# Two-layer block: convolution, attention, FFN and routed experts with adaptive norms

A Trainium2 kernel in Tile, and a series of changes to it. Each change is traced through the code, then its result is given.

The kernel runs a 256-token, 1024-wide block through a gated depthwise convolution, feed-forward, attention and eight routed experts, each modulated by rows computed from `c`. Most weights arrive by DMA into `raw` tiles and are split into a rounded part and a remainder, so that `mm3` forms a product from three matmuls. The 31 convolution taps are shared among VectorE, a ScalarE and GpSimd pair, and TensorE with diagonal matrices `dg`. Tiles of one tag share a fixed number of slots: `mm` has three PSUM banks, `acc` four, `side` one, `cd` four SBUF slots and `row` two. The framework derives the semaphores from reads and writes, and releases a slot when every access to its tile has finished.

## The inputs

The reference program's inputs, by name, type and shape:

~~~text
x: float32 [1, 256, 1024]
c: float32 [1, 1024]
ada_w: float32 [2, 1024, 6144]
ada_b: float32 [2, 6144]
ln_g: float32 [2, 2, 1024]
ln_b: float32 [2, 2, 1024]
conv_in_w: float32 [1, 1024, 2048]
conv_in_b: float32 [1, 2048]
conv_dw_w: float32 [1, 31, 1024]
conv_dw_b: float32 [1, 1024]
conv_norm_g: float32 [1, 1024]
conv_norm_b: float32 [1, 1024]
conv_out_w: float32 [1, 1024, 1024]
conv_out_b: float32 [1, 1024]
kv_ada_w: float32 [1024, 2048]
kv_ada_b: float32 [2048]
w_kv: float32 [1024, 2048]
w_q: float32 [1, 1024, 1024]
w_o: float32 [1, 1024, 1024]
ffn_w13: float32 [1, 1024, 5632]
ffn_w2: float32 [1, 2816, 1024]
router_w: float32 [1, 1024, 8]
router_b: float32 [1, 8]
moe_w13: float32 [1, 8, 1024, 7168]
moe_w2: float32 [1, 8, 3584, 1024]
~~~

## The kernel

This version passes the check below. Parts that the changes do not touch are left out, as marked.

~~~python
import math
from contextlib import ExitStack
import numpy as np
import concourse.bass as bass
import concourse.tile as tile
from concourse import mybir
from concourse.masks import make_identity
from concourse._compat import with_exitstack
F32 = mybir.dt.float32
F32R = mybir.dt.float32r
I32 = mybir.dt.int32
U32 = mybir.dt.uint32
AF = mybir.ActivationFunctionType
ALU = mybir.AluOpType
AX = mybir.AxisListType
P = 128
D = 1024
KB = D // P
S = 256
NT = S // P
CK = 31
H = 16
DH = 64
FF = 2816
NE = 8
FE = 3584
CAP = 128
ALPHA = (2.0 * 2) ** 0.25
EPS = 1e-5
SLOPES = [2.0 ** (-8.0 * (h + 1) / H) for h in range(H)]
MASKED = 2.56e32
_INS = ["x", "c", "ada_w", "ada_b", "ln_g", "ln_b", "conv_in_w", "conv_in_b", "conv_dw_w", "conv_dw_b",
        "conv_norm_g", "conv_norm_b", "conv_out_w", "conv_out_b", "kv_ada_w", "kv_ada_b", "w_kv", "w_q",
        "w_o", "ffn_w13", "ffn_w2", "router_w", "router_b", "moe_w13", "moe_w2"]
CONV_VECTOR = (((0, 0, CK), (2, 0, CK)), ((4, 0, CK), (5, 14, CK), (7, 24, CK)))
FIRST = 2
LN_ADD = ((1, 1),)
CONV_POOL = ((1, 0, CK), (3, 0, CK), (5, 0, 14))
CONV_TENSOR = ((6, 0, CK), (7, 0, 24))
@with_exitstack
def build(ctx: ExitStack, tc: tile.TileContext, a: dict, dbg: dict | None = None):
    nc = tc.nc
    cpool = ctx.enter_context(tc.tile_pool(name="cpool", bufs=1))
    wraw = ctx.enter_context(tc.tile_pool(name="wraw", bufs=6))
    wsp = ctx.enter_context(tc.tile_pool(name="wsp", bufs=3))
    act = ctx.enter_context(tc.tile_pool(name="act", bufs=1))
    tmp = ctx.enter_context(tc.tile_pool(name="tmp", bufs=2))
    small = ctx.enter_context(tc.tile_pool(name="small", bufs=2))
    psum = ctx.enter_context(tc.tile_pool(name="psum", bufs=4, space=bass.MemoryType.PSUM))
    def dump(name, ap):
        if dbg is not None and name in dbg:
            nc.sync.dma_start(dbg[name], ap)
    def after(*ins):
        stack = ExitStack()
        for i in ins:
            stack.enter_context(tc.issue_after(i.ins))
        return stack
    def mmps(name):
        return psum.tile([P, 512], F32, tag="mm", name=name, bufs=3)
    def accps(name):
        return psum.tile([P, 512], F32, tag="acc", name=name)
    def sideps(name):
        return psum.tile([P, 512], F32, tag="side", name=name, bufs=1)
    crows = small.tile([KB, P], F32, tag="crows", name="crows", bufs=1)
    nc.sync.dma_start(crows[:], a["c"][0].rearrange("(k p) -> k p", p=P))
    dwrows = tmp.tile([124, 2, P], F32, tag="g32", name="dwrows")
    nc.scalar.dma_start(dwrows[:], a["conv_dw_w"][0].rearrange("j (k p) -> (j k) p", p=P)
                        .rearrange("(u r) p -> r u p", u=2))
    ident = cpool.tile([P, P], F32, name="ident")
    make_identity(nc, ident)
    ones = cpool.tile([P, P], F32, name="ones")
    nc.gpsimd.memset(ones[:], 1.0)
    eps = cpool.tile([P, 1], F32, name="eps")
# ... lines 74 to 76 left out
    cact = cpool.tile([P, KB], F32, name="cact")
    nc.scalar.activation(cact[:], ps[:, :KB], AF.Sigmoid)
    nc.vector.tensor_tensor(cact[:], cact[:], ps[:, :KB], op=ALU.mult)
    crep = cpool.tile([P, KB, 32], F32, name="crep")
    nc.vector.tensor_copy(crep[:], cact[:, :, None].to_broadcast([P, KB, 32]))
    rows = tmp.tile([104, P], F32, tag="h32", name="rows")
# ... lines 83 to 89 left out
    dwT = cpool.tile([P, CK * KB], F32, name="dwT")
# ... lines 91 to 94 left out
    C_IN_B, C_DW_B, C_NG, C_NB, C_LNG, C_LNB = 0, 16, 24, 32, 40, 72
    xtm = act.tile([P, NT, D], F32, tag="xtm", name="xtm")
    def columns():
        cols = cpool.tile([P, 104], F32, name="cols")
        ps = mmps("ps_cols")
        nc.tensor.transpose(ps[:, :104], rows[:], ident[:104, :104])
        nc.vector.tensor_copy(cols[:], ps[:, :104])
        return cols
    spare = {"cout1": ("ab", 2), "cout2": ("ab", 2), "cout3": ("big0", 1), "e2_0_256": ("cd", 4), "eu0_1024_0": ("cd", 4), "eu0_1024_1": ("xtm", 1)}
    def load(src, shape, name, parts=1):
        if name in spare:
            tag, bufs = spare.pop(name)
            t = act.tile([P] + list(shape), F32, tag=tag, name=name, bufs=bufs)
        else:
            t = wraw.tile([P] + list(shape), F32, tag="raw", name=name)
        n = shape[0] // parts
        for i in range(parts):
            last_load[:] = [nc.sync.dma_start(t[:, i * n:(i + 1) * n], src[:, i * n:(i + 1) * n])]
        return t
    last_load = []
    last_split, last_mm, last_norm, last_gt = [], [], [], []
    def split(raw, shape, name, spare=False, parts=1, gates=(), sub=None):
        if spare:
            hi, lo = [act.tile([P] + list(shape), F32R, tag="cd", name=f"{name}_{u}", bufs=4) for u in "hl"]
        else:
            hi = wsp.tile([P] + list(shape), F32R, tag="whi", name=name + "_h")
            lo = wsp.tile([P] + list(shape), F32R, tag="wlo", name=name + "_l")
        n = shape[0] // parts
        for i in range(parts):
            ks = slice(i * n, (i + 1) * n)
            with after(*(gates[i] if gates else ())):
                ia = nc.scalar.activation(hi[:, ks], raw[:, ks], AF.Copy)
                iv = (sub or nc.vector).tensor_tensor(lo[:, ks], raw[:, ks], hi[:, ks].bitcast(F32), op=ALU.subtract)
        last_split[:] = [ia, iv]
        return hi, lo
    def wtile(src, shape, name, spare=False, parts=1, gates=()):
        return split(load(src, shape, name, 1 if gates else parts), shape, name, spare, parts, gates)
    def mm3(out, l, r, start, stop):
        (lh, ll), (rh, rl) = l, r
        nc.tensor.matmul(out, lh, rh, start=start, stop=False)
        nc.tensor.matmul(out, ll, rh, start=False, stop=False)
        return nc.tensor.matmul(out, lh, rl, start=False, stop=stop)
    class Ada:
        def __init__(self, w, b, name):
            self.w, self.b, self.name, self.k, self.raw, self.sum = w, b, name, [0, 0], {}, {}
            self.ps = sideps(name + "_ps")
        def fetch(self, h, n=KB // 2):
            for q in range(self.k[h], min(KB // 2, self.k[h] + n)):
                if (h, q) not in self.raw:
                    self.raw[h, q] = load(self.w[q * 2 * P:(q + 1) * 2 * P, h * D:(h + 1) * D]
                                          .rearrange("(j p) n -> p j n", p=P), [2, D], f"{self.name}_w{h}{q}",
                                              2 if (self.name, q) == ("e00", 3) else 1)
        def step(self, h, n=KB // 2):
            self.fetch(h, n)
            for q in range(self.k[h], min(KB // 2, self.k[h] + n)):
                raw = self.raw.pop((h, q))
                for j in range(2):
                    for g in range(4):
                        nc.tensor.matmul(self.ps[32 * g:32 * g + 32, h * 256:(h + 1) * 256], crep[:, 2 * q + j, :],
                                         raw[:, j, g * 256:(g + 1) * 256], start=(q == 0 and j == 0),
                                         stop=(q == KB // 2 - 1 and j == 1))
            self.k[h] = min(KB // 2, self.k[h] + n)
        def vstep(self, h, n=KB // 2):
            self.fetch(h, n)
            for q in range(self.k[h], min(KB // 2, self.k[h] + n)):
                raw = self.raw.pop((h, q))
                for j in range(2):
                    w, c = raw[:, j, :], cact[:, 2 * q + j:2 * q + j + 1]
                    if h not in self.sum:
                        self.sum[h] = tmp.tile([P, D], F32, tag="gm", name=f"{self.name}_s{h}"), q
# ... lines 165 to 169 left out
        def done(self, h):
            self.step(h)
            if h in self.sum:
                s, q = self.sum.pop(h)
                for g in range(4):
                    nc.tensor.matmul(self.ps[32 * g:32 * g + 32, h * 256:(h + 1) * 256], ones[:, :32],
                                     s[:, g * 256:(g + 1) * 256], start=(q == 0), stop=True)
            bias = tmp.tile([P, 256], F32, tag="adab", name=f"{self.name}_b{h}", bufs=2)
            nc.sync.dma_start(bias[:], self.b[h * D:(h + 1) * D].rearrange("(g n) -> g n", g=4)[:, None, :]
                              .to_broadcast([4, 32, 256]))
            e = small.tile([P, 256], F32, tag="adae", name=f"{self.name}_e{h}", bufs=2)
            nc.vector.tensor_tensor(e[:], self.ps[:, h * 256:(h + 1) * 256], bias[:], op=ALU.add)
            return e
    def ada_cols(e, name):
        c = small.tile([P, KB], F32, tag="adac", name=name + "_c", bufs=9)
        ps = mmps(name + "_tr")
        for m in range(2):
            nc.tensor.transpose(ps[:, m * P:(m + 1) * P], e[:, m * P:(m + 1) * P], ident[:])
        nc.vector.tensor_copy(c[:].rearrange("p (g m) -> p g m", g=4),
                              ps[:, :2 * P].rearrange("p (m g r) -> p g m r", m=2, g=4)[:, :, :, 0])
        return c
    def row_parts(e, name, bank=mmps):
        for g in range(4):
            ps = bank(f"{name}_ps{g}")
            gs = slice(32 * g, 32 * g + 1)
            nc.tensor.matmul(ps[:, :256], ones[gs, :], e[gs, :], start=True, stop=True)
            yield slice(g * 256, (g + 1) * 256), ps[:, :256]
    def gate_row(e, name, bank=mmps):
        r = act.tile([P, D], F32, tag="grow", name=name, bufs=1)
        for sl, ps in row_parts(e, name, bank):
            nc.scalar.activation(r[:, sl], ps, AF.Copy, bias=1.0)
        return r
    def row_bcast(src, name, tag="row", bufs=2):
        r = act.tile([P, D], F32, tag=tag, name=name, bufs=bufs)
        nc.sync.dma_start(r[:], src[None, :].to_broadcast([P, D]))
        return r
    def affine(sc, sh, ln, name):
        A = small.tile([P, KB], F32, tag="affA", name=name + "_A", bufs=4)
        B = small.tile([P, KB], F32, tag="affB", name=name + "_B", bufs=4)
# ... lines 209 to 218 left out
    def pair8(name, tag, shape=(KB, S)):
        n = {"ab": 2, "cd": 4}[tag]
        return [act.tile([P] + list(shape), F32R, tag=tag, name=f"{name}_{u}", bufs=n) for u in "hl"]
    def to_dmajor(src, name):
        pss = [accps(f"{name}_tr{q}") for q in range(KB // 2)]
        for t in range(NT):
            for q in range(KB // 2):
                for j in range(2):
                    k = 2 * q + j
                    tr = nc.tensor.transpose(pss[q][:, j * S + t * P:j * S + (t + 1) * P],
                                             src[:, t, k * P:(k + 1) * P], ident[:])
        last_mm[:] = [tr]
        return pss
    def modulate(pss, aff, name, tag):
        (A, B), (hh, hl) = aff, tag if isinstance(tag, tuple) else pair8(name, tag)
        for q, ps in enumerate(pss):
            h32 = tmp.tile([P, 2, S], F32, tag="h32", name=f"{name}_f{q}")
            ks = slice(2 * q, 2 * q + 2)
            for j in range(2):
                k = 2 * q + j
                la = nc.scalar.activation(h32[:, j, :], ps[:, j * S:(j + 1) * S], AF.Copy if B is None else AF.Identity,
                                          scale=A[:, k:k + 1], **({} if B is None else {"bias": B[:, k:k + 1]}))
            nc.vector.tensor_copy(hh[:, ks, :], h32[:])
            low = hl[q // 2][:, q % 2 * 2:q % 2 * 2 + 2, :] if isinstance(hl, list) else hl[:, ks, :]
            lv = nc.vector.tensor_tensor(low, h32[:], hh[:, ks, :].bitcast(F32), op=ALU.subtract)
        return (hh, hl), (la, lv)
    def rstd_of(var, name, n=1, out=None):
        w = small.tile([P, 3, n], F32, tag=f"lnw{n}", name=name + "_w")
        v, t, r = w[:, 0], w[:, 1], w[:, 2]
        nc.scalar.activation(t, var, AF.Sqrt, bias=eps[:, 0:1])
        nc.vector.tensor_scalar(v, var, EPS, -0.5, op0=ALU.add, op1=ALU.mult)
        nc.vector.reciprocal(r, t)
        if n == 1:
            nc.vector.scalar_tensor_tensor(t, r, v, r, op0=ALU.mult, op1=ALU.mult)
        else:
            nc.vector.tensor_tensor(t, r, r, op=ALU.mult)
            nc.vector.tensor_tensor(t, t, v, op=ALU.mult)
        to = r if out is None else out
        nc.vector.scalar_tensor_tensor(to, t, 1.5, r, op0=ALU.add, op1=ALU.mult)
        return to
    def post_ln(acc, G, XB, name):
        xhat = act.tile([P, NT, D], F32, tag="big0", name=name)
        for t in range(NT):
            st = small.tile([P, 2, 6], F32, tag="bnst", name=f"{name}_st{t}")
# ... lines 263 to 268 left out
            mv = small.tile([P, 2], F32, tag="bnmv", name=f"{name}_mv{t}")
# ... lines 270 to 272 left out
            nmr = small.tile([P, 1], F32, tag="bnnm", name=f"{name}_nm{t}")
# ... lines 274 to 280 left out
    def ln_rows(ln):
        l, i = divmod(ln, 2)
        return row_bcast(a["ln_g"][l, i], f"lng{ln}"), row_bcast(a["ln_b"][l, i], f"lnb{ln}")
    def next_xb(xhat, rows, name):
        xb = act.tile([P, NT, D], F32, tag="xtm", name=name)
# ... lines 286 to 296 left out
    def rows_tm(acc, tiles, nrows):
        for t in range(NT):
            ts = slice(t * P, (t + 1) * P)
            for n in range(2):
                cs = slice(n * 512, (n + 1) * 512)
                for r0, (gh, gl, b0), (wh, wl) in tiles:
                    for j in range(2):
                        last_mm[:] = [mm3(acc[t][n][:], (gh[:, b0 + j, ts], gl[:, b0 + j, ts]), (wh[:, j, cs], wl[:, j, cs]),
                            r0 + j * P == 0, r0 + j * P == nrows - P)]
    def row_tile(w, r0, name, spare=False):
        return wtile(w[r0:r0 + 2 * P, :].rearrange("(k p) n -> p k n", p=P), [2, D], f"{name}{r0}", spare)
    def proj_tm(hT, w, name, behind=()):
        acc = [[accps(f"{name}_a{t}{n}") for n in range(2)] for t in range(NT)]
        tiles = [(q * 2 * P, (hT[0], hT[1], 2 * q), w[q] if isinstance(w, list) else row_tile(w, q * 2 * P, name))
                 for q in range(KB // 2)]
        for i, part in enumerate((tiles[:1], tiles[1:2], tiles[2:])):
            with after(*behind[i:i + 1]):
                rows_tm(acc, part, D)
        return acc
    def coltile(w, c0, width, q, name, parts=1, gates=()):
        if f"{name}_{q}" in early:
            return early.pop(f"{name}_{q}")
        n = 2048 // width
        return wtile(w[q * n * P:(q + 1) * n * P, c0:c0 + width].rearrange("(k p) n -> p k n", p=P), [n, width],
                     f"{name}_{q}", parts=parts, gates=gates)
    early = {}
    def colchunk(w, c0, width, name, lead=(), parts=1):
        return list(lead) + [coltile(w, c0, width, q, name, parts) for q in range(len(lead), KB * width // 2048)]
    def dmajor(ps, tiles, hT):
        k0 = 0
        for wh, wl in tiles:
            n = wh.shape[1]
            for f in range(2 * len(ps)):
                out = ps[f // 2][:, f % 2 * S:(f % 2 + 1) * S]
                fs = slice(f * P, (f + 1) * P)
                for k in range(n):
                    low = hT[1][(k0 + k) // 4][:, (k0 + k) % 4, :] if isinstance(hT[1], list) else hT[1][:, k0 + k, :]
                    mm3(out, (wh[:, k, fs], wl[:, k, fs]), (hT[0][:, k0 + k, :], low),
                        k0 + k == 0 and f % 2 == 0, k0 + k == KB - 1 and f % 2 == 1)
            k0 += n
    aw, ab = a["ada_w"], a["ada_b"]
    def ada_group(l, g, name):
        return Ada(aw[l, :, g * 2048:(g + 1) * 2048], ab[l, g * 2048:(g + 1) * 2048], name)
    dgs = {}
    def tap_w(i, j):
        return dwT[:, j * KB + i:j * KB + i + 1]
    def conv_diag(i, u):
        dgs[i, u] = act.tile([P, 16, P], F32, tag="cd", name=f"dg{i}_{u}", bufs=4)
        for j in range(16 * u, min(dict((b, e) for b, _, e in CONV_TENSOR)[i], 16 * u + 16)):
            nc.scalar.activation(dgs[i, u][:, j % 16, :], ident[:], AF.Copy, scale=tap_w(i, j))
    win = a["conv_in_w"][0]
    def in_cols(t):
        return (D if t % 2 == 0 else 0) + t // 2 * 256
    for i, u in ((CONV_TENSOR[0][0], 0), (CONV_TENSOR[0][0], 1), (CONV_TENSOR[1][0], 0)):
        conv_diag(i, u)
    e00 = ada_group(0, 0, "e00")
    e00.step(1, 3)
    nc.sync.dma_start(xtm[:], a["x"][0].rearrange("(t p) d -> p t d", p=P))
    e00.step(1)
    cols = columns()
    xps = to_dmajor(xtm, "x")
    c00c = ada_cols(e00.done(1), "c00c")
    A = small.tile([P, KB], F32, tag="affA", name="aff0_A", bufs=4)
    nc.vector.tensor_scalar(A[:], c00c[:], 1.0, None, op0=ALU.add)
    hs = (act.tile([P, KB, S], F32R, tag="big0", name="hs0_h"),
          [tmp.tile([P, KB // 2, S], F32R, tag="gm", name=f"hs0_l{u}") for u in range(2)])
    modulate(xps, (A, None), "hs0", hs)
    wfirst, psfirst = [], []
    for t in range(FIRST):
        wfirst += colchunk(win, in_cols(t), 256, f"ci{t}", parts=1 if t else 2)
        psfirst.append(mmps(f"cip{t}"))
        dmajor([psfirst[-1]], wfirst[-1:], hs)
    c00h = ada_cols(e00.done(0), "c00h")
    hT, behind = modulate(xps, (A, c00h), "h0", "ab")
    shp = small.tile([P, KB, 2], F32R, tag="shp", name="shp", bufs=1)
    nc.vector.tensor_copy(shp[:, :, 0], c00h[:])
    nc.vector.tensor_tensor(shp[:, :, 1], c00h[:], shp[:, :, 0].bitcast(F32), op=ALU.subtract)
    psr = sideps("shw")
    for t, (wh, wl) in enumerate(wfirst):
        for k in range(KB):
            for u, w in enumerate((wh, wl)):
                nc.tensor.matmul(psr[0:2, t * 256:(t + 1) * 256], shp[:, k, :], w[:, k, :], start=(t == k == u == 0),
                                 stop=(t == FIRST - 1 and k == KB - 1 and u == 1))
    shr = tmp.tile([P, FIRST * 256], F32, tag="g32", name="shr")
    nc.vector.tensor_copy(shr[0:2, :], psr[0:2, :FIRST * 256])
    psc = mmps("shc")
    for f in range(2 * FIRST):
        nc.tensor.matmul(psc[:, f:f + 1], shr[0:2, f * P:(f + 1) * P], ones[0:2, 0:1], start=True, stop=True)
    cin = small.tile([P, FIRST, 2], F32, tag="cin", name="cin", bufs=1)
    for t in range(FIRST):
        b0 = C_IN_B + in_cols(t) // P
        nc.vector.tensor_tensor(cin[:, t, :], psc[:, 2 * t:2 * t + 2], cols[:, b0:b0 + 2], op=ALU.add)
    U = act.tile([P, KB, S + CK - 1], F32, tag="big0", name="U")
    nc.gpsimd.memset(U[:, :, 0:CK - 1], 0.0)
    dw = act.tile([P, KB, S], F32, tag="cd", name="dw", bufs=4)
    def conv_vector(grp):
        dst, ps = {}, [accps(f"cvv{i}") for i, _, _ in grp]
        for u, (i, j0, j1) in enumerate(grp):
            dst[i] = dw[:, i, :] if j0 == 0 else tmp.tile([P, S], F32, tag="g32", name=f"cp{i}")[:]
        for j in range(CK):
            for u, (i, j0, j1) in enumerate(grp):
                part = ps[u][:, :S]
                if j == j0:
                    nc.vector.tensor_scalar(part, U[:, i, j:j + S], tap_w(i, j),
                                            cols[:, C_DW_B + i:C_DW_B + i + 1] if j == 0 else None, op0=ALU.mult,
                                            **({"op1": ALU.add} if j == 0 else {}))
                elif j0 < j < j1:
                    nc.vector.scalar_tensor_tensor(part if j < j1 - 1 else dst[i], U[:, i, j:j + S], tap_w(i, j), part,
                                                   op0=ALU.mult, op1=ALU.add)
        return dst
    conv_last, conv_evac = [], []
    def conv_pool(i, j0, j1):
        nc.scalar.activation(dw[:, i, :], U[:, i, j0:j0 + S], AF.Identity, scale=tap_w(i, j0),
                             bias=cols[:, C_DW_B + i:C_DW_B + i + 1])
        for b0 in range(j0 + 1, j1, 4):
            pr = tmp.tile([P, 4, S], F32, tag="gm", name=f"pr{i}_{b0}")
            for j in range(b0, min(j1, b0 + 4)):
                ia = nc.scalar.activation(pr[:, j - b0, :], U[:, i, j:j + S], AF.Copy, scale=tap_w(i, j))
                iv = nc.gpsimd.tensor_tensor(dw[:, i, :], dw[:, i, :], pr[:, j - b0, :], op=ALU.add)
                conv_last[:] = [ia, iv]
    def conv_tensor(i, j0, j1):
        ps = mmps(f"cv{i}")
        for j in range(j0, j1):
            nc.tensor.matmul(ps[:, :S], dgs[i, j // 16][:, j % 16, :], U[:, i, j:j + S], start=(j == j0),
                             stop=(j == j1 - 1))
        conv_evac[:] = [nc.scalar.activation(dw[:, i, :], ps[:, :S], AF.Identity, bias=cols[:, C_DW_B + i:C_DW_B + i + 1])]
    def in_tile(t):
        b0 = C_IN_B + in_cols(t) // P
        if t < FIRST:
            return psfirst[t], [cin[:, t, f:f + 1] for f in range(2)]
        with after(*behind):
            w = colchunk(win, in_cols(t), 256, f"ci{t}")
        ps = mmps(f"cip{t}")
        dmajor([ps], w, hT)
        return ps, [cols[:, b0 + f:b0 + f + 1] for f in range(2)]
    for ch in range(4):
        ps, bias = in_tile(2 * ch)
        sg = tmp.tile([P, 2, S], F32, tag="h32", name=f"sg{ch}")
        for j in range(2):
            nc.scalar.activation(sg[:, j, :], ps[:, j * S:(j + 1) * S], AF.Sigmoid, bias=bias[j])
        ps, bias = in_tile(2 * ch + 1)
        for j in range(2):
            nc.vector.scalar_tensor_tensor(U[:, ch * 2 + j, CK - 1:], ps[:, j * S:(j + 1) * S], bias[j], sg[:, j, :],
                                           op0=ALU.add, op1=ALU.mult)
    for i, j0, j1 in CONV_POOL:
        conv_pool(i, j0, j1)
    parts = {}
    for grp in CONV_VECTOR:
        parts.update(conv_vector(grp))
    with after(*last_load):
        bout = row_bcast(a["conv_out_b"][0], "bout")
        lnr = ln_rows(0)
    e01 = ada_group(0, 1, "e01")
    e01.step(0)
    e01.step(1, 2)
    conv_tensor(*CONV_TENSOR[0])
    conv_diag(CONV_TENSOR[1][0], 1)
    conv_tensor(*CONV_TENSOR[1])
    e01_0 = e01.done(0)
    for i, j0, j1 in (p for grp in CONV_VECTOR for p in grp):
        if j0:
            conv_last.append(nc.vector.tensor_tensor(dw[:, i, :], dw[:, i, :], parts[i], op=ALU.add))
    dump("U", U[:, :, CK - 1:])
    dump("dw", dw[:])
    wout = []
    for q in range(KB // 2):
        raw = load(a["conv_out_w"][0][q * 2 * P:(q + 1) * 2 * P, :].rearrange("(k p) n -> p k n", p=P), [2, D], f"cout{q}")
        with after(*conv_last, *(conv_evac if q else ())):
            wout.append(split(raw, [2, D], f"cout{q}", q == 3, sub=nc.gpsimd))
    bst = small.tile([P, NT, KB // 2, 6], F32, tag="cnst", name="cn_st", bufs=1)
    for i, k0 in enumerate((0, 2, 4, 6)):
        ps = mmps(f"cn_tr{k0}")
        for t in range(NT):
            for j in range(2):
                tr = nc.tensor.transpose(ps[:, t * S + j * P:t * S + (j + 1) * P], dw[:, k0 + j, t * P:(t + 1) * P], ident[:])
        for t in range(NT):
            nc.vector.bn_stats(bst[:, t, i, :], ps[:, t * S:(t + 1) * S])
    mv = small.tile([P, NT, 2], F32, tag="cnmv", name="cn_mv", bufs=1)
    for t in range(NT):
        nc.vector.bn_aggr(mv[:, t, :], bst[:, t])
    rn = small.tile([P, 2, NT], F32, tag="cnrn", name="cn_rn", bufs=1)
    rc = rstd_of(mv[:, :, 1], "cn", n=NT)
    dgm = tmp.tile([P, 2 * NT, P], F32, tag="g32", name="cn_dg")
# ... lines 480 to 482 left out
    for t in range(NT):
        nc.vector.tensor_scalar(dgm[:, NT + t, :], ident[:], rn[:, 0, t:t + 1], None, op0=ALU.mult)
    e02 = ada_group(0, 2, "e02")
    with after(tr):
        e01.step(1)
        e01_1 = e01.done(1)
        e02.step(0, 2)
    e02.fetch(0)
    psr = accps("cn_rows")
    for u in range(2):
        rows = nc.tensor.matmul(psr[:, u * S:(u + 1) * S], ones[:],
                                dgm[:, u * NT:(u + 1) * NT, :].rearrange("p t c -> p (t c)"), start=True, stop=True)
    with after(rows):
        e02.step(0)
        G01 = gate_row(e01_0, "G01")
        c01h = ada_cols(e01_1, "c01h")
        e02.fetch(1)
    zh, zl = pair8("z", "ab")
    for q in range(KB // 2):
        ks = slice(2 * q, 2 * q + 2)
        for u, op in enumerate((ALU.mult, ALU.add)):
            nc.vector.tensor_tensor(dw[:, ks, :], dw[:, ks, :],
                                    psr[:, None, u * S:(u + 1) * S].to_broadcast([P, 2, S]), op=op)
        z32 = tmp.tile([P, 2, S], F32, tag="h32", name=f"z{q}")
# ... lines 507 to 533 left out
    def ffn_up(c0, width, lead=()):
        nb = width // P
        gt = act.tile([P, 2, nb, S], F32R, tag="cd", name=f"gt{c0}", bufs=4)
# ... lines 537 to 541 left out
        for q, ps in enumerate(pss):
            ss.append(tmp.tile([P, 512], F32, tag="h32", name=f"s{c0}_{q}"))
# ... lines 544 to 547 left out
        for q, ps in enumerate(pss):
            g = tmp.tile([P, 512], F32, tag="g32", name=f"g{c0}_{q}")
# ... lines 550 to 554 left out
        return [(c0 + 2 * q * P, (gh, gl, 2 * q)) for q in range(nb // 2)]
    def ffn_down(parts):
        rows_tm(acc, [(r0, b0, row_tile(w2, r0, "f2_")) for r0, b0 in parts], FF)
    pend = []
# ... lines 559 to 603 left out
    qT = act.tile([P, KB, S], F32, tag="big0", name="qT")
    kT = act.tile([P, KB, S], F32, tag="cd", name="kT", bufs=4)
    V = act.tile([P, NT, D], F32, tag="cd", name="V", bufs=4)
# ... lines 607 to 622 left out
    SP = [(0, P), (P, P + S)]
    dist = act.tile([P, P + S], F32, tag="dist", name="dist")
# ... lines 625 to 630 left out
    def scores(hb, bank):
        sc = act.tile([P, 2, P + S], F32, tag="cd", name=f"sc{hb}", bufs=4)
        mx = small.tile([P, NT, 2], F32, tag="mx", name=f"mx{hb}")
        sm = small.tile([P, NT, 2], F32, tag="sm", name=f"sm{hb}")
# ... lines 635 to 662 left out
    for hb in range(KB):
        sc = scs.pop(hb)
        pso = mmps(f"pso{hb}")
        PT = tmp.tile([P, 2, S + P], F32, tag="gm", name=f"PT{hb}")
# ... lines 667 to 684 left out
    sel = cpool.tile([P, NE], F32, name="sel")
# ... lines 686 to 688 left out
    rw = act.tile([P, KB, 32], F32, tag="dist", name="rw")
    nc.gpsimd.memset(rw[:], 0.0)
    nc.sync.dma_start(rw[:, :, :NE], a["router_w"][0].rearrange("(k p) e -> p k e", p=P))
    rb = act.tile([P, NE], F32, tag="rb", name="rb")
    nc.sync.dma_start(rb[:], a["router_b"][0][None, :].to_broadcast([P, NE]))
    ioe = small.tile([P, CAP], F32, tag="ioe", name="ioe", bufs=1)
    nc.gpsimd.iota(ioe[:], pattern=[[1, CAP]], base=0, channel_multiplier=0, allow_small_or_imprecise_dtypes=True)
    tri = cpool.tile([P, P], F32, name="tri")
# ... lines 697 to 703 left out
    A, B = affine(c12c[:], c11h[:], 2, "aff3")
    psl = mmps("logits")
    for q, ps in enumerate(pss):
        h32 = tmp.tile([P, 2, S], F32, tag="h32", name=f"r_f{q}")
# ... lines 708 to 718 left out
    lgT = tmp.tile([P, S], F32, tag="g32", name="lgT")
# ... lines 720 to 728 left out
    lg = small.tile([P, NT, NE], F32, tag="lg", name="lg", bufs=1)
# ... lines 730 to 732 left out
    top = small.tile([P, NT, 8], F32, tag="top", name="top", bufs=1)
    tix = small.tile([P, NT, 8], U32, tag="tix", name="tix", bufs=1)
# ... lines 735 to 737 left out
    tif = small.tile([P, NT, 2], F32, tag="tif", name="tif", bufs=1)
    nc.vector.tensor_copy(tif[:], tix[:, :, 0:2])
    pick = small.tile([P, NT, 2, NE], F32, tag="pick", name="pick", bufs=1)
    nc.vector.tensor_tensor(pick[:], ioe[:, None, None, :NE].to_broadcast([P, NT, 2, NE]),
                            tif[:, :, :, None].to_broadcast([P, NT, 2, NE]), op=ALU.is_equal)
    M = small.tile([P, NT, NE], F32, tag="M", name="M", bufs=1)
# ... lines 744 to 748 left out
    m1 = small.tile([P, NT, NE], F32, tag="m1", name="m1", bufs=1)
    nc.vector.tensor_scalar(m1[:], M[:], -4096.0, 4096.0, op0=ALU.mult, op1=ALU.add)
    pos = small.tile([P, NT, NE], F32, tag="pos", name="pos", bufs=1)
    last_pos = nc.vector.tensor_tensor(pos[:], m1[:], psp[:, 0:2 * NE].rearrange("p (t e) -> p t e", t=NT), op=ALU.add)
    pos2 = small.tile([P, NT, NE], F32, tag="pos2", name="pos2", bufs=1)
    gates = small.tile([P, NT, NE], F32, tag="gates", name="gates", bufs=1)
    cmi = small.tile([P, 1], I32, tag="cmi", name="cmi", bufs=1)
    w01 = small.tile([P, 2, NT], F32, tag="w01", name="w01", bufs=1)
    nc.vector.tensor_tensor(w01[:, 1, :], top[:, :, 1], top[:, :, 0], op=ALU.subtract)
    nc.scalar.activation(w01[:, 1, :], w01[:, 1, :], AF.Exp)
    def route_rest():
# ... lines 760 to 762 left out
        for t in range(NT):
            nc.vector.tensor_scalar(gates[:, t, :], pick[:, t, 0, :], w01[:, 0, t:t + 1], None, op0=ALU.mult)
            nc.vector.scalar_tensor_tensor(gates[:, t, :], pick[:, t, 1, :], w01[:, 1, t:t + 1], gates[:, t, :],
                                           op0=ALU.mult, op1=ALU.add)
        nc.vector.tensor_scalar(pos2[:], pos[:], -float(CAP), None, op0=ALU.add)
        psn = mmps("cnt")
        nc.tensor.matmul(psn[:, 0:NE], ones[:], M[:, 0, :], start=True, stop=False)
        nc.tensor.matmul(psn[:, 0:NE], ones[:], M[:, 1, :], start=False, stop=True)
        cmax = small.tile([P, 1], F32, tag="cmax", name="cmax", bufs=1)
        nc.vector.tensor_reduce(cmax[:], psn[:, 0:NE], axis=AX.X, op=ALU.max)
        nc.vector.tensor_copy(cmi[:], cmax[:])
    e12_1 = e12.done(1)
    fine = []
    for nm in ("ln_g", "ln_b"):
        fine.append(tmp.tile([P, 256], F32, tag="adab", name=f"fin_{nm}", bufs=2))
        nc.sync.dma_start(fine[-1][0:P:32, :], a[nm][1, 1].rearrange("(g n) -> g n", g=4))
    class Gather:
        def __init__(self, e0, n, posx, name):
            self.n, self.name = n, name
            self.oneh = tmp.tile([P, NT, n, CAP], F32R, tag="oneh", name=name + "_P", bufs=1)
            for t in range(NT):
                for i in range(n):
                    self.last = nc.vector.tensor_scalar(self.oneh[:, t, i, :], ioe[:], posx[:, t, e0 + i:e0 + i + 1],
                                                        None, op0=ALU.is_equal)
            self.xe = [act.tile([P, 2, KB, CAP], F32R, tag="cd", name=f"{name}_x{i}", bufs=4) for i in range(n)]
            self.pt = [act.tile([P, S], F32R, tag="pt", name=f"{name}_pt{i}", bufs=4) for i in range(n)]
        def block(self, k, bank=mmps):
            n, w = self.n, self.n * CAP
            ps = bank(f"{self.name}_ps{k}")
            for t in range(NT):
                for u, src in enumerate((xgh, xgl)):
                    nc.tensor.matmul(ps[:, :w], src[:, t, k * P:(k + 1) * P],
                                     self.oneh[:, t].rearrange("p n c -> p (n c)"),
                                     start=(t == 0 and u == 0), stop=(t == NT - 1 and u == 1))
            x32 = tmp.tile([P, n, CAP], F32, tag="h32", name=f"{self.name}_f{k}")
            nc.scalar.activation(x32[:].rearrange("p n c -> p (n c)"), ps[:, :w], AF.Identity, scale=A[:, k:k + 1],
# ... lines 799 to 804 left out
        def transposes(self):
            for i in range(self.n):
                ps = sideps(f"{self.name}_pt{i}")
                for t in range(NT):
                    nc.tensor.transpose(ps[:, t * P:(t + 1) * P], self.oneh[:, t, i, :].bitcast(F32), ident[:])
                nc.scalar.activation(self.pt[i][:], ps[:, :S], AF.Copy)
        def result(self):
            return [(x[:, 0], x[:, 1], p) for x, p in zip(self.xe, self.pt)]
    def exp_up(e, j, xe, lead=()):
# ... lines 814 to 824 left out
        s = tmp.tile([P, 512], F32, tag="h32", name=f"es{e}_{j}")
        g = tmp.tile([P, 512], F32, tag="g32", name=f"eg{e}_{j}")
# ... lines 827 to 831 left out
        gt = tmp.tile([P, 2, 4, CAP], F32R, tag="gm", name=f"egt{e}_{j}")
# ... lines 833 to 839 left out
    def exp_down(e, j, gh, gl):
# ... lines 841 to 844 left out
        if e == NE - 1 and j == FE // 512 - 1:
            for n in range(2):
# ... lines 847 to 849 left out
                raw = wraw.tile([P, 4, 512], F32, tag="raw", name=name)
                hi = wsp.tile([P, 4, 512], F32R, tag="whi", name=name + "_h")
                lo = wsp.tile([P, 4, 512], F32R, tag="wlo", name=name + "_l")
# ... lines 853 to 872 left out
    def weigh(e):
        o = oacc.pop(e)
        om = act.tile([P, 2, 2, 512], F32R, tag="big0", name=f"om{e}")
        for n in range(2):
            ns = slice(n * 512, (n + 1) * 512)
            og = tmp.tile([P, 512], F32, tag="g32", name=f"og{e}_{n}")
            nc.vector.tensor_tensor(og[:], o[n][:], G12[:, ns], op=ALU.mult)
            nc.scalar.activation(om[:, n, 0, :], og[:], AF.Copy)
            nc.vector.tensor_tensor(om[:, n, 1, :], og[:], om[:, n, 0, :].bitcast(F32), op=ALU.subtract)
        return om
    def combine(e, om, pt, n):
        ns = slice(n * 512, (n + 1) * 512)
        for t in range(NT):
            ps = mmps(f"cb{e}_{n}{t}")
            nc.tensor.matmul(ps[:], pt[:, t * P:(t + 1) * P], om[:, n, 0, :], start=True, stop=False)
            nc.tensor.matmul(ps[:], pt[:, t * P:(t + 1) * P], om[:, n, 1, :], start=False, stop=True)
            onto(e, ps, t, ns)
    def onto(e, ps, t, ns):
        nc.vector.scalar_tensor_tensor(xb[:, t, ns], ps[:], gates[:, t, e:e + 1], xb[:, t, ns], op0=ALU.mult,
                                       op1=ALU.add)
    def finish(e, pt):
        o = oacc.pop(e)
        for n in range(2):
            ns = slice(n * 512, (n + 1) * 512)
            og = tmp.tile([P, 512], F32, tag="g32", name=f"og{e}_{n}")
            nc.vector.tensor_tensor(og[:], o[n][:], G12[:, ns], op=ALU.mult)
            for t in range(NT):
                ps = mmps(f"cb{e}_{n}{t}")
                nc.tensor.matmul(ps[:], pt[:, t * P:(t + 1) * P].bitcast(F32), og[:], start=True, stop=True)
                onto(e, ps, t, ns)
    def experts(posx, name, lead=None, first=None, fin=None):
        gat = Gather(0, 2, posx, f"{name}0")
        hot = gat.last
# ... lines 906 to 909 left out
        for e in range(NE):
            for j in range(FE // 512):
# ... lines 912 to 934 left out
                pend = nxt
                if e % 2 and e < NE - 1:
                    if j == 1:
                        with after(*last_gt[2:]):
                            gat = Gather(e + 1, 2, posx, f"{name}{e + 1}")
                    elif 2 <= j < 6:
                        gat.block(2 * j - 4)
                        gat.block(2 * j - 3)
                    elif j == 6:
                        gat.transposes()
                        xes += gat.result()
                if e == NE - 1 and j == 0 and fin is not None:
                    fin()
        exp_down(*pend)
        finish(NE - 1, xes[NE - 1][2])
    fin = []
    def fin_rows():
        for u, e in enumerate(fine):
            r = act.tile([P, D], F32, tag="row", name=f"fin{u}", bufs=2)
            for sl, ps in row_parts(e, f"fin{u}"):
                nc.scalar.activation(r[:, sl], ps, AF.Copy)
            fin.append(r)
    G12 = None
    def gate2():
        nonlocal G12
        G12 = gate_row(e12_1, "G12")
    def resid():
        nonlocal xb
        xb = next_xb(xh2, lnr, "xb3")
    experts(pos, "g", lead, {(0, 1): route_rest, (0, 4): gate2, (0, 5): resid}, fin_rows)
    g, b = fin
    mvf = small.tile([P, NT, 2], F32, tag="mvf", name="mvf", bufs=1)
    rf = small.tile([P, NT], F32, tag="rf", name="rf", bufs=1)
    xo = act.tile([P, NT, D], F32, tag="big0", name="xo")
    def final_norm(name):
        for t in range(NT):
            st = small.tile([P, 2, 6], F32, tag="bnst", name=f"{name}_st{t}")
            for n in range(2):
                nc.vector.bn_stats(st[:, n, :], xb[:, t, n * 512:(n + 1) * 512])
            nc.vector.bn_aggr(mvf[:, t, :], st[:])
        rstd_of(mvf[:, :, 1], name, NT, rf[:])
        for t in range(NT):
            for n in range(2):
                ns = slice(n * 512, (n + 1) * 512)
                nc.vector.scalar_tensor_tensor(xo[:, t, ns], xb[:, t, ns], mvf[:, t, 0:1], g[:, ns], op0=ALU.subtract,
                                               op1=ALU.mult)
# ... lines 981 to 991 left out
def kernel(**inputs):
# ... lines 993 to 999 left out
    for name in _INS:
        v = _np.ascontiguousarray(inputs[name])
        arrays[f"in_{name}_dram"] = v
        args[name] = nc.dram_tensor(f"in_{name}_dram", v.shape, _mybir.dt.from_np(v.dtype), kind="ExternalInput").ap()
    args["out"] = nc.dram_tensor("out_0_dram", (1, S, D), F32, kind="ExternalOutput").ap()
# ... lines 1005 to 1009 left out
~~~

## The check

Each version is built for the chip and then run in the instruction-level simulator with its race detector on. The run must end, and the outputs must be finite and agree with the reference within bounds. A version can fail by a data race (a PSUM bank conflict among them), a semaphore race, a deadlock, NaN or inf, wrong values, a read of memory that it has not written, or a refusal by the build. The simulator fills memory that was never written with NaN and refuses most reads of bytes that still belong to an earlier tile. Tile gives a tile its slot at its first write; tiles of one tag take their slots in the order in which the code first writes them, while other ready work may be reordered; a deadlock over slots is found when the kernel is built.

## Change 1, to the kernel above

~~~diff
--- before.py
+++ after.py
@@ -366,26 +366,27 @@
         wfirst += colchunk(win, in_cols(t), 256, f"ci{t}", parts=1 if t else 2)
         psfirst.append(mmps(f"cip{t}"))
         dmajor([psfirst[-1]], wfirst[-1:], hs)
+    for i, u in ((CONV_TENSOR[0][0], 0), (CONV_TENSOR[0][0], 1), (CONV_TENSOR[1][0], 0)):
+        conv_diag(i, u)
     c00h = ada_cols(e00.done(0), "c00h")
     hT, behind = modulate(xps, (A, c00h), "h0", "ab")
     shp = small.tile([P, KB, 2], F32R, tag="shp", name="shp", bufs=1)
     nc.vector.tensor_copy(shp[:, :, 0], c00h[:])
     nc.vector.tensor_tensor(shp[:, :, 1], c00h[:], shp[:, :, 0].bitcast(F32), op=ALU.subtract)
-    psr = sideps("shw")
+    pssh = sideps("shw")
     for t, (wh, wl) in enumerate(wfirst):
-        for k in range(KB):
-            for u, w in enumerate((wh, wl)):
-                nc.tensor.matmul(psr[0:2, t * 256:(t + 1) * 256], shp[:, k, :], w[:, k, :], start=(t == k == u == 0),
-                                 stop=(t == FIRST - 1 and k == KB - 1 and u == 1))
-    shr = tmp.tile([P, FIRST * 256], F32, tag="g32", name="shr")
-    nc.vector.tensor_copy(shr[0:2, :], psr[0:2, :FIRST * 256])
-    psc = mmps("shc")
-    for f in range(2 * FIRST):
-        nc.tensor.matmul(psc[:, f:f + 1], shr[0:2, f * P:(f + 1) * P], ones[0:2, 0:1], start=True, stop=True)
+        for f in range(2):
+            c = (2 * t + f) * 2
+            for k in range(KB):
+                for u, w in enumerate((wh, wl)):
+                    nc.tensor.matmul(pssh[:, c:c + 2], w[:, k, f * P:(f + 1) * P], shp[:, k, :],
+                                     start=(t == f == k == u == 0),
+                                     stop=(t == FIRST - 1 and f == 1 and k == KB - 1 and u == 1))
     cin = small.tile([P, FIRST, 2], F32, tag="cin", name="cin", bufs=1)
+    nc.vector.tensor_reduce(cin[:], pssh[:, :FIRST * 4].rearrange("p (t f u) -> p t f u", f=2, u=2), axis=AX.X, op=ALU.add)
     for t in range(FIRST):
         b0 = C_IN_B + in_cols(t) // P
-        nc.vector.tensor_tensor(cin[:, t, :], psc[:, 2 * t:2 * t + 2], cols[:, b0:b0 + 2], op=ALU.add)
+        nc.vector.tensor_tensor(cin[:, t, :], cin[:, t, :], cols[:, b0:b0 + 2], op=ALU.add)
     U = act.tile([P, KB, S + CK - 1], F32, tag="big0", name="U")
     nc.gpsimd.memset(U[:, :, 0:CK - 1], 0.0)
     dw = act.tile([P, KB, S], F32, tag="cd", name="dw", bufs=4)
~~~

The change repeats the three `conv_diag` calls after the first input tiles and computes the shift term with weights stationary, accumulating in `pssh` and reducing into `cin`. Two things are to be checked: whether the four `cd` slots can hold both sets of `dg` tiles and then `dw` without a circular wait, and whether one `start` in `pssh` lets every two-column group begin from a clean sum.

`cd` has `bufs=4`, and the code first writes it in the order `dg6_0`, `dg6_1`, `dg7_0`, the same three again, then `dw`; `hs` sits in `big0` and `gm`. `dgs[i, u] =` rebinds each key before any `conv_tensor` call, so the first three tiles have only their own ScalarE writes as accesses and release when those end. The second set takes the fourth slot and two released ones, and `dw` takes the last. `conv_diag(CONV_TENSOR[1][0], 1)` comes after the matmuls of `conv_tensor(*CONV_TENSOR[0])`, which release two. No wait returns to itself.

In `pssh` the groups start at columns 0, 2, 4 and 6, each with 8 × 2 = 16 matmuls over 128 output partitions. Only `t == f == k == u == 0` has `start`. The Trainium skill's page "PSUM — Partial Sum Buffer" states that this clears the written bits of the whole bank on the quadrants written, and that a later matmul overwrites where a bit is clear and adds where it is set. Disjoint columns therefore each begin clean, and `tensor_reduce` sums the two columns of each pair into `cin`.

Verdict: it passes the check.

Result: the version passed the check.

## Change 2, to the kernel above

~~~diff
--- before.py
+++ after.py
@@ -32,11 +32,12 @@
 _INS = ["x", "c", "ada_w", "ada_b", "ln_g", "ln_b", "conv_in_w", "conv_in_b", "conv_dw_w", "conv_dw_b",
         "conv_norm_g", "conv_norm_b", "conv_out_w", "conv_out_b", "kv_ada_w", "kv_ada_b", "w_kv", "w_q",
         "w_o", "ffn_w13", "ffn_w2", "router_w", "router_b", "moe_w13", "moe_w2"]
-CONV_VECTOR = (((0, 0, CK), (2, 0, CK)), ((4, 0, CK), (5, 14, CK), (7, 24, CK)))
+CONV_VECTOR = (((0, 0, CK), (2, 0, CK)), ((4, 0, CK), (5, 11, CK), (7, 27, CK)))
 FIRST = 2
+SPLIT_POOL = ("ci2_0", "ci4_0", )
 LN_ADD = ((1, 1),)
-CONV_POOL = ((1, 0, CK), (3, 0, CK), (5, 0, 14))
-CONV_TENSOR = ((6, 0, CK), (7, 0, 24))
+CONV_POOL = ((1, 0, CK), (3, 0, CK), (5, 0, 11))
+CONV_TENSOR = ((6, 0, CK), (7, 0, 27))
 @with_exitstack
 def build(ctx: ExitStack, tc: tile.TileContext, a: dict, dbg: dict | None = None):
     nc = tc.nc
@@ -128,7 +129,8 @@
         last_split[:] = [ia, iv]
         return hi, lo
     def wtile(src, shape, name, spare=False, parts=1, gates=()):
-        return split(load(src, shape, name, 1 if gates else parts), shape, name, spare, parts, gates)
+        return split(load(src, shape, name, 1 if gates else parts), shape, name, spare, parts, gates,
+                     nc.gpsimd if name in SPLIT_POOL else None)
     def mm3(out, l, r, start, stop):
         (lh, ll), (rh, rl) = l, r
         nc.tensor.matmul(out, lh, rh, start=start, stop=False)
@@ -180,9 +182,9 @@
             e = small.tile([P, 256], F32, tag="adae", name=f"{self.name}_e{h}", bufs=2)
             nc.vector.tensor_tensor(e[:], self.ps[:, h * 256:(h + 1) * 256], bias[:], op=ALU.add)
             return e
-    def ada_cols(e, name):
+    def ada_cols(e, name, bank=mmps):
         c = small.tile([P, KB], F32, tag="adac", name=name + "_c", bufs=9)
-        ps = mmps(name + "_tr")
+        ps = bank(name + "_tr")
         for m in range(2):
             nc.tensor.transpose(ps[:, m * P:(m + 1) * P], e[:, m * P:(m + 1) * P], ident[:])
         nc.vector.tensor_copy(c[:].rearrange("p (g m) -> p g m", g=4),
@@ -347,8 +349,8 @@
     win = a["conv_in_w"][0]
     def in_cols(t):
         return (D if t % 2 == 0 else 0) + t // 2 * 256
-    for i, u in ((CONV_TENSOR[0][0], 0), (CONV_TENSOR[0][0], 1), (CONV_TENSOR[1][0], 0)):
-        conv_diag(i, u)
+    conv_diag(CONV_TENSOR[0][0], 0)
+    conv_diag(CONV_TENSOR[0][0], 1)
     e00 = ada_group(0, 0, "e00")
     e00.step(1, 3)
     nc.sync.dma_start(xtm[:], a["x"][0].rearrange("(t p) d -> p t d", p=P))
@@ -360,17 +362,23 @@
     nc.vector.tensor_scalar(A[:], c00c[:], 1.0, None, op0=ALU.add)
     hs = (act.tile([P, KB, S], F32R, tag="big0", name="hs0_h"),
           [tmp.tile([P, KB // 2, S], F32R, tag="gm", name=f"hs0_l{u}") for u in range(2)])
-    modulate(xps, (A, None), "hs0", hs)
-    wfirst, psfirst = [], []
+    _, (la, _) = modulate(xps, (A, None), "hs0", hs)
+    with after(la):
+        conv_diag(CONV_TENSOR[1][0], 0)
+    wfirst = []
     for t in range(FIRST):
+        if t:
+            e00.fetch(0, 3)
         wfirst += colchunk(win, in_cols(t), 256, f"ci{t}", parts=1 if t else 2)
-        psfirst.append(mmps(f"cip{t}"))
-        dmajor([psfirst[-1]], wfirst[-1:], hs)
-    c00h = ada_cols(e00.done(0), "c00h")
+    c00h = ada_cols(e00.done(0), "c00h", sideps)
     hT, behind = modulate(xps, (A, c00h), "h0", "ab")
     shp = small.tile([P, KB, 2], F32R, tag="shp", name="shp", bufs=1)
     nc.vector.tensor_copy(shp[:, :, 0], c00h[:])
-    nc.vector.tensor_tensor(shp[:, :, 1], c00h[:], shp[:, :, 0].bitcast(F32), op=ALU.subtract)
+    ishp = nc.vector.tensor_tensor(shp[:, :, 1], c00h[:], shp[:, :, 0].bitcast(F32), op=ALU.subtract)
+    psfirst = []
+    for t in range(FIRST):
+        psfirst.append(mmps(f"cip{t}"))
+        dmajor([psfirst[-1]], wfirst[t:t + 1], hs)
     psr = sideps("shw")
     for t, (wh, wl) in enumerate(wfirst):
         for k in range(KB):
@@ -379,7 +387,7 @@
                                  stop=(t == FIRST - 1 and k == KB - 1 and u == 1))
     shr = tmp.tile([P, FIRST * 256], F32, tag="g32", name="shr")
     nc.vector.tensor_copy(shr[0:2, :], psr[0:2, :FIRST * 256])
-    psc = mmps("shc")
+    psc = psr
     for f in range(2 * FIRST):
         nc.tensor.matmul(psc[:, f:f + 1], shr[0:2, f * P:(f + 1) * P], ones[0:2, 0:1], start=True, stop=True)
     cin = small.tile([P, FIRST, 2], F32, tag="cin", name="cin", bufs=1)
@@ -388,7 +396,6 @@
         nc.vector.tensor_tensor(cin[:, t, :], psc[:, 2 * t:2 * t + 2], cols[:, b0:b0 + 2], op=ALU.add)
     U = act.tile([P, KB, S + CK - 1], F32, tag="big0", name="U")
     nc.gpsimd.memset(U[:, :, 0:CK - 1], 0.0)
-    dw = act.tile([P, KB, S], F32, tag="cd", name="dw", bufs=4)
     def conv_vector(grp):
         dst, ps = {}, [accps(f"cvv{i}") for i, _, _ in grp]
         for u, (i, j0, j1) in enumerate(grp):
@@ -424,8 +431,8 @@
         b0 = C_IN_B + in_cols(t) // P
         if t < FIRST:
             return psfirst[t], [cin[:, t, f:f + 1] for f in range(2)]
-        with after(*behind):
-            w = colchunk(win, in_cols(t), 256, f"ci{t}")
+        with after(*(behind if t > FIRST else [ishp])):
+            w = colchunk(win, in_cols(t), 256, f"ci{t}", parts=1)
         ps = mmps(f"cip{t}")
         dmajor([ps], w, hT)
         return ps, [cols[:, b0 + f:b0 + f + 1] for f in range(2)]
@@ -438,6 +445,8 @@
         for j in range(2):
             nc.vector.scalar_tensor_tensor(U[:, ch * 2 + j, CK - 1:], ps[:, j * S:(j + 1) * S], bias[j], sg[:, j, :],
                                            op0=ALU.add, op1=ALU.mult)
+        if ch == 0:
+            dw = act.tile([P, KB, S], F32, tag="cd", name="dw", bufs=4)
     for i, j0, j1 in CONV_POOL:
         conv_pool(i, j0, j1)
     parts = {}
@@ -464,6 +473,7 @@
         with after(*conv_last, *(conv_evac if q else ())):
             wout.append(split(raw, [2, D], f"cout{q}", q == 3, sub=nc.gpsimd))
     bst = small.tile([P, NT, KB // 2, 6], F32, tag="cnst", name="cn_st", bufs=1)
+    trs = []
     for i, k0 in enumerate((0, 2, 4, 6)):
         ps = mmps(f"cn_tr{k0}")
         for t in range(NT):
@@ -471,6 +481,7 @@
                 tr = nc.tensor.transpose(ps[:, t * S + j * P:t * S + (j + 1) * P], dw[:, k0 + j, t * P:(t + 1) * P], ident[:])
         for t in range(NT):
             nc.vector.bn_stats(bst[:, t, i, :], ps[:, t * S:(t + 1) * S])
+        trs.append(tr)
     mv = small.tile([P, NT, 2], F32, tag="cnmv", name="cn_mv", bufs=1)
     for t in range(NT):
         nc.vector.bn_aggr(mv[:, t, :], bst[:, t])
@@ -483,7 +494,7 @@
     for t in range(NT):
         nc.vector.tensor_scalar(dgm[:, NT + t, :], ident[:], rn[:, 0, t:t + 1], None, op0=ALU.mult)
     e02 = ada_group(0, 2, "e02")
-    with after(tr):
+    with after(*trs):
         e01.step(1)
         e01_1 = e01.done(1)
         e02.step(0, 2)
~~~

The change rebalances convolution taps, moves the subtractions of two weight splits to GpSimd, and reorders the opening so that `c00h` precedes the `psfirst` matmuls, with `psc` sharing `psr`. Two things are to be checked: whether the single `side` bank passes from `e00_ps` to `c00h_tr` to `shw` with every earlier read done, and whether the `raw` and `cd` slots are first written in an order that always lets one free.

`sideps` has `bufs=1`. `e00_ps` is read by the adds in `e00.done(1)` and `e00.done(0)`, which need no other `side` tile. The transposes into `c00h_tr` read the `e` of the second add; `shw` is first written by matmuls that read `shp`, made from the copy out of `c00h_tr`. With `psc = psr`, the four closing matmuls read `shr`, already copied from all 512 columns. Each is a whole group, and `start` clears bits, not data, so columns 0 to 3 all reach `cin`.

`raw` has six slots, first written by four `e00` tiles of half 1, `ci0_0`, three of half 0, `ci1_0`, the last of half 0, then `ci2_0`. The `e00` tiles release after matmuls needing, besides the tile itself, `crep` and the held `e00_ps`; `ci0_0` to `ci2_0` release after splits into three `whi` and `wlo` slots. None waits for a later `raw` tile. In `cd`, `dg6_0`, `dg6_1`, `dg7_0` and `dw` fill four slots, and the matmuls of `conv_tensor(*CONV_TENSOR[0])` release two before `conv_diag(CONV_TENSOR[1][0], 1)`.

Verdict: it passes the check.

Result: the version passed the check.

## Change 3, on top of change 1

~~~diff
--- before.py
+++ after.py
@@ -33,7 +33,7 @@
         "conv_norm_g", "conv_norm_b", "conv_out_w", "conv_out_b", "kv_ada_w", "kv_ada_b", "w_kv", "w_q",
         "w_o", "ffn_w13", "ffn_w2", "router_w", "router_b", "moe_w13", "moe_w2"]
 CONV_VECTOR = (((0, 0, CK), (2, 0, CK)), ((4, 0, CK), (5, 14, CK), (7, 24, CK)))
-FIRST = 2
+FIRST = 3
 LN_ADD = ((1, 1),)
 CONV_POOL = ((1, 0, CK), (3, 0, CK), (5, 0, 14))
 CONV_TENSOR = ((6, 0, CK), (7, 0, 24))
@@ -239,8 +239,7 @@
                 la = nc.scalar.activation(h32[:, j, :], ps[:, j * S:(j + 1) * S], AF.Copy if B is None else AF.Identity,
                                           scale=A[:, k:k + 1], **({} if B is None else {"bias": B[:, k:k + 1]}))
             nc.vector.tensor_copy(hh[:, ks, :], h32[:])
-            low = hl[q // 2][:, q % 2 * 2:q % 2 * 2 + 2, :] if isinstance(hl, list) else hl[:, ks, :]
-            lv = nc.vector.tensor_tensor(low, h32[:], hh[:, ks, :].bitcast(F32), op=ALU.subtract)
+            lv = nc.vector.tensor_tensor(hl[:, ks, :], h32[:], hh[:, ks, :].bitcast(F32), op=ALU.subtract)
         return (hh, hl), (la, lv)
     def rstd_of(var, name, n=1, out=None):
         w = small.tile([P, 3, n], F32, tag=f"lnw{n}", name=name + "_w")
@@ -330,8 +329,7 @@
                 out = ps[f // 2][:, f % 2 * S:(f % 2 + 1) * S]
                 fs = slice(f * P, (f + 1) * P)
                 for k in range(n):
-                    low = hT[1][(k0 + k) // 4][:, (k0 + k) % 4, :] if isinstance(hT[1], list) else hT[1][:, k0 + k, :]
-                    mm3(out, (wh[:, k, fs], wl[:, k, fs]), (hT[0][:, k0 + k, :], low),
+                    mm3(out, (wh[:, k, fs], wl[:, k, fs]), (hT[0][:, k0 + k, :], hT[1][:, k0 + k, :]),
                         k0 + k == 0 and f % 2 == 0, k0 + k == KB - 1 and f % 2 == 1)
             k0 += n
     aw, ab = a["ada_w"], a["ada_b"]
@@ -347,8 +345,6 @@
     win = a["conv_in_w"][0]
     def in_cols(t):
         return (D if t % 2 == 0 else 0) + t // 2 * 256
-    for i, u in ((CONV_TENSOR[0][0], 0), (CONV_TENSOR[0][0], 1), (CONV_TENSOR[1][0], 0)):
-        conv_diag(i, u)
     e00 = ada_group(0, 0, "e00")
     e00.step(1, 3)
     nc.sync.dma_start(xtm[:], a["x"][0].rearrange("(t p) d -> p t d", p=P))
@@ -358,9 +354,7 @@
     c00c = ada_cols(e00.done(1), "c00c")
     A = small.tile([P, KB], F32, tag="affA", name="aff0_A", bufs=4)
     nc.vector.tensor_scalar(A[:], c00c[:], 1.0, None, op0=ALU.add)
-    hs = (act.tile([P, KB, S], F32R, tag="big0", name="hs0_h"),
-          [tmp.tile([P, KB // 2, S], F32R, tag="gm", name=f"hs0_l{u}") for u in range(2)])
-    modulate(xps, (A, None), "hs0", hs)
+    hs, _ = modulate(xps, (A, None), "hs0", "cd")
     wfirst, psfirst = [], []
     for t in range(FIRST):
         wfirst += colchunk(win, in_cols(t), 256, f"ci{t}", parts=1 if t else 2)
~~~

The change raises `FIRST` to three, moves `hs` to a `cd` pair, drops the list form of its low half, and keeps only the later `conv_diag` calls. Two things are to be checked: whether the `cd` slots of `hs` come free for the `dg` tiles and `dw`, and whether `c00h_tr` can get one of the three `mm` banks while the `psfirst` tiles await `cin`.

`pair8("hs0", "cd")` takes two of four `cd` slots, and `dg6_0` and `dg6_1` take the others. `hs` is made from `A` with no shift, so it needs `c00c` and not `c00h`. Its readers are the three `dmajor` calls into `cip0`, `cip1` and `cip2`, whose weights fill the three `whi` and `wlo` slots and which read no `dg` tile. They finish, both slots of `hs` release, and `dg7_0` and `dw` fit.

`mmps` has `bufs=3`. In code order `cip0`, `cip1` and `cip2` are first written before `ada_cols(e00.done(0), "c00h")`, whose `ps = mmps(name + "_tr")` asks for a fourth bank. The `cip` tiles are read only in the input loop, by the Sigmoid and the `scalar_tensor_tensor`, both with a bias from `cin`. `cin` is reduced from `pssh`; the `pssh` matmuls read `shp`; `shp` is copied from `c00h`; `c00h` is copied out of `c00h_tr`. So `c00h_tr` waits for a bank whose reader waits for `c00h_tr`, with all three banks held. The circle is closed and the build stops in a deadlock.

Verdict: it deadlocks.

Result: the version deadlocked.

~~~text
DeadlockException: Deadlock detected!
Tile rw_4848 (needed by I-4849, InstMemset from kernel.py::685) is waiting for a slot of tag 'dist' of pool 'act' (bufs=1); all of that tag's slots are held by dist_4224.
Tile cout3_1354 (needed by I-1355, InstDMACopy from kernel.py::112) is waiting for a slot of tag 'big0' of pool 'act' (bufs=1); all of that tag's slots are held by U_604.
Tile lnb0_1199 (needed by I-1200, InstDMACopy from kernel.py::204) is waiting for a slot of tag 'row' of pool 'act' (bufs=2); all of that tag's slots are held by bout_1195, lng0_1197.
Tile c00h_tr_473 (needed by I-474, InstMatmult from kernel.py::187) is waiting for a slot of tag 'mm' of pool 'psum' (bufs=3); all of that tag's slots are held by cip0_218, cip1_273, cip2_328.
[cut]
~~~

## Change 4, on top of change 2

~~~diff
--- before.py
+++ after.py
@@ -783,10 +783,6 @@
         nc.vector.tensor_reduce(cmax[:], psn[:, 0:NE], axis=AX.X, op=ALU.max)
         nc.vector.tensor_copy(cmi[:], cmax[:])
     e12_1 = e12.done(1)
-    fine = []
-    for nm in ("ln_g", "ln_b"):
-        fine.append(tmp.tile([P, 256], F32, tag="adab", name=f"fin_{nm}", bufs=2))
-        nc.sync.dma_start(fine[-1][0:P:32, :], a[nm][1, 1].rearrange("(g n) -> g n", g=4))
     class Gather:
         def __init__(self, e0, n, posx, name):
             self.n, self.name = n, name
@@ -960,11 +956,8 @@
         finish(NE - 1, xes[NE - 1][2])
     fin = []
     def fin_rows():
-        for u, e in enumerate(fine):
-            r = act.tile([P, D], F32, tag="row", name=f"fin{u}", bufs=2)
-            for sl, ps in row_parts(e, f"fin{u}"):
-                nc.scalar.activation(r[:, sl], ps, AF.Copy)
-            fin.append(r)
+        fin.append(row_bcast(a["ln_g"][1, 1], "fin_g"))
+        fin.append(row_bcast(a["ln_b"][1, 1], "fin_b"))
     G12 = None
     def gate2():
         nonlocal G12
~~~

The change removes the `fine` tiles and the matmul broadcast from `fin_rows`, which now fetches the last norm's gain and bias as full rows with `row_bcast`. Two things are to be checked: whether `g` and `b` hold on all partitions the values that `final_norm` expects, and whether the two `row` slots have no reader of `lnr` outstanding that depends on work behind the new DMAs.

The removed path kept four 256-wide segments on partitions 0, 32, 64 and 96, and `row_parts` spread each over 128 partitions with a row of `ones`. Now `row_bcast` writes `r[:]` from `src[None, :].to_broadcast([P, D])`, so each of 128 partitions receives all 1024 values of `a["ln_g"][1, 1]` or `a["ln_b"][1, 1]`. `fin` starts empty and `fin_rows` appends gain, then bias; `g, b = fin` follows `experts`. `final_norm` reads `g[:, ns]` in two halves of 512, all inside the written row, and that read depends on the DMA.

`ln_rows` returns two `row_bcast` tiles, which fill the two `row` slots. Their reader `next_xb(xh2, lnr, "xb3")` is registered at `(0, 5)`, while `fin_rows` is called under `e == NE - 1 and j == 0`. What stands behind the new DMAs includes the last expert's later loads on `nc.sync`, `final_norm` and the code after it. `resid` consumes `xh2` and `lnr`, both produced earlier in the code, and its `xb3` takes the `xtm` slot after `eu0_1024_1`, which releases after its split, so it needs none of these. Its read completes, both slots release, and the two rows are written.

Verdict: it passes the check.

Result: the version passed the check.
